# A change to a kernel

A Trainium2 kernel in raw Bass. Each change is traced through the code before it is run; then its result is given, and at the end why.

## The inputs

From the reference program:

~~~python
D_MODEL = 1024
BATCH = 1
SEQ = 256
DEPTH = 1
N_HEADS = 16
N_KV_GROUPS = 4
HEADS_PER_GROUP = N_HEADS // N_KV_GROUPS
D_QK = 96
D_V = 64
CMP_BLOCK = 32
CMP_STRIDE = 16
CMP_HIDDEN = 256
SLC_BLOCK = 64
SLC_TOPN = 16
SLC_QUERY_BLOCK = 64
WINDOW = 512
WIN_QUERY_BLOCK = 128
ATTN_SCALE = D_QK ** -0.5
FORCE_BONUS = 1e6
N_BUCKETS = 32
MAX_DISTANCE = 128
CONV_CHANNELS = D_MODEL
CONV_WIDTH = 31
PEER_HEADS = 8
PEER_NKEYS = 128
PEER_EXPERTS = PEER_NKEYS * PEER_NKEYS
PEER_DQ = 256
PEER_TOPK = 16
PEER_TOKEN_BLOCK = 128
Q_COLS = N_HEADS * D_QK
K_COLS = N_KV_GROUPS * D_QK
V_COLS = N_KV_GROUPS * D_V
NSA_GATE_COLS = 3 * N_HEADS
GLU_COLS = 2 * CONV_CHANNELS
MERGE_COLS = 2 * D_MODEL
IN_SPLITS = (Q_COLS, K_COLS, K_COLS, K_COLS, V_COLS, V_COLS, V_COLS, NSA_GATE_COLS, GLU_COLS, MERGE_COLS)
IN_COLS = sum(IN_SPLITS)
NORM_EPS = 1e-6
NEG_INF = -1e30
kernel_name = 'hybrid_nsa_conformer_peer_block'
~~~

The reference program's inputs, by name, type and shape:

~~~text
x: float32 [1, 256, 1024]
c: float32 [1, 1024]
w_ada: float32 [1, 1024, 6144]
b_ada: float32 [1, 6144]
g_pre_mix: float32 [1, 1024]
g_post_mix: float32 [1, 1024]
g_pre_ffn: float32 [1, 1024]
g_post_ffn: float32 [1, 1024]
rel_table: float32 [32, 16]
w_in: float32 [1, 1024, 7600]
cmp_w1k: float32 [1, 3072, 256]
cmp_w2k: float32 [1, 256, 96]
cmp_pos_k: float32 [1, 32, 96]
cmp_w1v: float32 [1, 2048, 256]
cmp_w2v: float32 [1, 256, 64]
cmp_pos_v: float32 [1, 32, 64]
w_attn_out: float32 [1, 1024, 1024]
conv_w: float32 [1, 31, 1, 1024]
conv_b: float32 [1, 1024]
conv_ln_g: float32 [1, 1024]
conv_ln_b: float32 [1, 1024]
w_conv_out: float32 [1, 1024, 1024]
w_out: float32 [1, 1024, 1024]
peer_wq: float32 [1, 1024, 2048]
peer_subkeys: float32 [1, 8, 2, 128, 128]
peer_u: float32 [1, 16384, 1024]
peer_v: float32 [1, 16384, 1024]
~~~

## The kernel

This version passes the check below. Parts that the changes do not touch are left out, as marked.

~~~python
from contextlib import ExitStack
import numpy as np
import concourse.bass as bass
from concourse import mybir
F32 = mybir.dt.float32
I32 = mybir.dt.int32
U32 = mybir.dt.uint32
ALU = mybir.AluOpType
ACT = mybir.ActivationFunctionType
AX = mybir.AxisListType.X
P = 128
D = 1024
DT = D // P
SEQ = 256
TT = SEQ // P
HEADS = 16
GROUPS = 4
REP = HEADS // GROUPS
DQK = 96
DV = 64
CMP_L = 32
CMP_ST = 16
NCMP = SEQ // CMP_ST - 1
NBLK = SEQ // CMP_ST
NFAR = (P - CMP_L) // CMP_ST + 1
NCG = GROUPS * NBLK - 1
HID = 256
SCALE = DQK ** -0.5
BUCKETS = 32
MAXDIST = 128
TAPS = 31
PADT = TAPS - 1
PH = 8
NK = 128
TOPK = 16
NE = PH * TOPK
REV = 2 * SEQ - 1
COPIES = 16
EPS = 1e-6
NEG = -1e30
RING = 8
ROUND = 8
CH = 4
CPT = NE // CH
HU = 1
SEG = HU * TOPK // CH
UNITS = TT * CPT // SEG
T_GLU, T_MERGE, T_QUAD, T_VC, T_V, T_CO, T_AO, T_OUT, T_WQ, TILES = 0, 16, 32, 53, 55, 63, 71, 79, 87, 103
BLK = P - DQK
EVACS = [1] * T_QUAD + [2] * (T_VC - T_QUAD) + [4] * (T_V - T_VC)
T_REV, T_W1 = 28, T_V
M_FIRST = 8
SOON, SLOTS, LATE = 9, 16, 56
DEEP = 4
C_BADA, C_GPM, C_GOM, C_GPF, C_GOF, C_CB, C_LG, C_LB, C_CW = 0, 48, 56, 64, 72, 80, 88, 96, 104
NCOLS = C_CW + TAPS * DT
VHALF = (2 * GROUPS * DV + 3 * HEADS) // 2
def row_places():
    order, place, before, seen = list(range(SOON)), [], [], {}
    for n in range(TT * NE):
        if n == LATE:
            order = list(range(SOON, SLOTS)) + order
        s = order.pop(0)
        order.append(s)
        place.append(s)
        before.append(seen.get(s, (0, -1)))
        seen[s] = (before[n][0] + 1, n)
    return place, before
PLACE, BEFORE = row_places()
def landed(n):
    return 16 * (BEFORE[n][0] + 1)
class Chain:
    def __init__(self, eng, sem):
        self.eng, self.sem, self.n, self.k = eng, sem, 0, 0
    def add(self, ins):
        ins.then_inc(self.sem, 1)
        self.k += 1
        return self.n + self.k
    def link(self, ins):
        self.eng.wait_ge(self.sem, self.add(ins))
    def enter(self, i, per):
        self.base, self.per = self.n + self.k, per
        self.n, self.k = self.base + i * per, 0
    def leave(self, times):
        assert self.k == self.per, self.k
        self.n, self.k = self.base + self.per * times, 0
def build(nc, a, out):
    ctx = ExitStack()
    with ctx:
        def sb(name, shape, dt=F32):
            return ctx.enter_context(nc.sbuf_tensor(name, shape, dt))
        def sem(name):
            return ctx.enter_context(nc.semaphore(name))
# ... lines 94 to 107 left out
        V = sb("V", [P, TT, 2 * GROUPS * DV])
        gates = sb("gates", [P, TT, 3, HEADS])
        upad = upad_.rearrange("p (j t) -> p j t", j=DT)
# ... lines 111 to 122 left out
        rows = [qf[:, v * D:(v + 1) * D] for v in range(3)] + [V[:, :, :].rearrange("p a b -> p (a b)")]
# ... lines 124 to 132 left out
        S_ = pair[:, 0:D]
        S = yf.rearrange("p (u b t) -> p u b t", u=4, b=2)
        revsb = pair[0:HEADS, 0:512]
        wide = S_.rearrange("p (j t) -> p j t", j=DT)
        junk = sc[:, 0:1024]
        tmp = pair[:, D:2 * D]
        PT = arena[:, 8:12, :].rearrange("p a b -> p (a b)").rearrange("p (u k t) -> p u k t", u=2, t=512)
        scaled = [tmp, sc[:, 1024:2048]]
# ... lines 141 to 148 left out
        cols = sb("cols", [P, NCOLS])
        mod = sb("mod", [P, 48])
# ... lines 151 to 153 left out
        shift = sb("shift", [P, DT])
        A1 = sb("A1", [P, DT])
        vec4 = sb("vec4", [P, 4, DT])
        table = sb("table", [BUCKETS + 1, HEADS])
        posk = sb("posk", [P, CMP_L])
        posv = sb("posv", [P, CMP_ST])
        w2k = sb("w2k", [P, 2, DQK])
# ... lines 161 to 171 left out
        Z = sb("Z", [P, 2, 2])
        rz = sb("rz", [P, 2, 2])
        coef = sb("coef", [P, 2, 2])
        ident = sb("ident", [P, P])
        ones = sb("ones", [P, P])
# ... lines 177 to 183 left out
        EU = SEG * CH
# ... lines 185 to 199 left out
        pb = ctx.enter_context(nc.psum_tensor("pb", [P, 8, 512], F32))
# ... lines 201 to 207 left out
        ring_used, ada_used = sem("ring_used"), sem("ada_used")
# ... lines 209 to 211 left out
        a_evac, a_v, a_gk, a_hk, a_kc, a_gv, a_hv, a_vc, a_stdc, a_z = (
            sem(n) for n in ("a_evac", "a_v", "a_gk", "a_hk", "a_kc", "a_gv", "a_hv", "a_vc", "a_stdc", "a_z"))
        p_tk, p_tv, w1v_in = sem("p_tk"), sem("p_tv"), sem("w1v_in")
        a_cexp, a_exp, a_pt, a_pct, a_row, a_h2T, a_q, a_wexp = (
            sem(n) for n in ("a_cexp", "a_exp", "a_pt", "a_pct", "a_row", "a_h2T", "a_q", "a_wexp"))
        a_s = sem("a_s")
        a_turn, a_gl, a_dg = sem("a_turn"), sem("a_gl"), sem("a_dg")
        p_rev, p_xT, p_mean, p_var, p_hk, p_kc, p_hv, p_vc = (
            sem(n) for n in ("p_rev", "p_xT", "p_mean", "p_var", "p_hk", "p_kc",
                             "p_hv", "p_vc"))
        p_cs, p_s, p_t, p_ct, p_o, p_row, p_h2T, p_sc = (
            sem(n) for n in ("p_cs", "p_s", "p_t", "p_ct", "p_o", "p_row", "p_h2T",
                             "p_sc"))
        v_chain, v_xs, v_hT, v_y, v_pos, v_sq, v_yn, v_zb = (
            sem(n) for n in ("v_chain", "v_xs", "v_hT", "v_y", "v_pos", "v_sq", "v_yn", "v_zb"))
        v_cs, v_csub, v_st, v_mx, v_m, v_row, v_x2, v_h2 = (
            sem(n) for n in ("v_cs", "v_csub", "v_st", "v_mx", "v_m", "v_row", "v_x2",
                             "v_h2"))
        v_idx, v_wsub, v_cf, v_out = sem("v_idx"), sem("v_wsub"), sem("v_cf"), sem("v_out")
        row_in = [sem(f"row_in{i}") for i in range(SLOTS)]
        v_dot, p_row_used = sem("v_dot"), sem("p_row_used")
        o_done = sem("o_done")
        rev_dram = nc.dram_tensor("rev_scratch", (HEADS, COPIES, REV), F32).ap()
        def group_of(gi):
            return divmod(gi, GROUPS)
        def evacuated(n):
            return sum(EVACS[:n + 1])
        def unit_keys(n):
            tt, g = group_of(n // REP)
            return tt, g * REP + n % REP, g, n % REP, P * (tt + 1)
        NU = TT * HEADS
        block = ctx.enter_context(nc.Block())
        @block.sync
        def _(sp):
            sp.dma_start(x[:, :, :], a["x"].rearrange("(t p) d -> p t d", p=P)).then_inc(s_x, 16)
            sp.dma_start(cact, a["c"].partition_broadcast(P)).then_inc(s_c, 16)
            sp.dma_start(cols[:, :], a["cols"]).then_inc(s_cols, 16)
            for k in range(DT):
                sp.dma_start(first_ada[2 * k], a["w_ada"][k]).then_inc(ada_in[k], 16)
# ... lines 251 to 258 left out
            def load(n):
                sp.wait_ge(ring_used, n - RING + 1)
                sp.dma_start(ring[:, n % RING, :], a["w_stream"][n]).then_inc(ring_in[n % RING], 16)
# ... lines 262 to 279 left out
        def _(g):
            g_ch = Chain(g, g_chain)
            g_ch.link(nc.gpsimd.memset(table[BUCKETS:BUCKETS + 1, :], NEG))
            nc.gpsimd.memset(eps[:, :], EPS).then_inc(g_const, 1)
            nc.gpsimd.memset(ones[:, :], 1.0 / D).then_inc(g_const, 1)
            g_ch.link(nc.gpsimd.memset(ident[:, :], 0.0))
            nc.gpsimd.affine_select(out=ident[:, :], in_=ident[:, :], compare_op=ALU.not_equal, fill=1.0, base=0,
                                    pattern=[[-1, P]], channel_multiplier=1).then_inc(g_const, 1)
            nc.gpsimd.iota(iota16[:, :], pattern=[[1, TOPK]], base=0, channel_multiplier=0,
                           allow_small_or_imprecise_dtypes=True).then_inc(g_const, 1)
            nc.gpsimd.memset(tbc[:, 0, :, NFAR:NCMP], NEG).then_inc(g_rowok, 1)
            g_ch.link(nc.gpsimd.memset(rowok[:, :], 1.0))
# ... lines 292 to 294 left out
                for k in range(8):
                    g.wait_ge(ada_used, i * 8 + k - 7)
                    g.dma_start(adaw[:, k, :], a["w_ada"][i * 8 + k]).then_inc(ada_more[k], 16)
            g.wait_ge(p_hk, 1)
            g.dma_start(w1[:, 0:CMP_ST, :], a["w1v"]).then_inc(w1v_in, 16)
            g.wait_ge(rev_out, 16)
            g.wait_ge(p_hv, 1)
            for i in range(P // COPIES):
                g.dma_start(tb[i * COPIES:(i + 1) * COPIES],
                            bass.AP(rev_dram.tensor, P - 1 - i * COPIES,
                                    [[REV - 1, COPIES], [COPIES * REV, HEADS], [1, SEQ]])).then_inc(tb_in, 16)
            g.wait_ge(p_s, NU)
            g.dma_start(subk, a["subkeys"]).then_inc(sub_in, 16)
            g.wait_ge(v_st, NU)
            g.wait_ge(v_m, DT)
            for n in range(TT * NE):
                c, e = divmod(n, CH)
                if n % (SEG * CH) == 0:
                    g.wait_ge(v_idx, n // (SEG * CH) + 1)
                if n == LATE:
                    g.wait_ge(ring_used, TILES)
                    g.wait_ge(p_sc, 2 * PH)
                if BEFORE[n][0]:
                    g.wait_ge(p_row_used, BEFORE[n][1] + 1)
# ... lines 319 to 323 left out
        def _(pe):
# ... lines 325 to 333 left out
            def column_tile(bank, tile, src, ready=None):
                w = ring[:, tile % RING, :]
                pe.wait_ge(ring_in[tile % RING], 16 * (tile // RING + 1))
                for k in range(DT):
                    if ready is not None:
                        pe.wait_ge(ready, k + 1)
                    last = mm(pb[:, bank, 0:SEQ], w[:, k * P:(k + 1) * P], src[:, k, :],
                              start=(k == 0), stop=(k == DT - 1))
                last.then_inc(ring_used, 1)
            def projection(first, last):
                for n in range(first, last):
                    pe.wait_ge(a_evac, evacuated(n - (8 if n < 12 else 4)))
                    column_tile(n % 4, n, hT)
# ... lines 347 to 356 left out
            pe.wait_ge(s_oh, 16)
            mm(pb[0:HEADS, 4, :], table[:, :], ohr, start=True, stop=True).then_inc(p_rev, 1)
            projection(13, T_V)
            def token_tile(k, tile, src, banks, width):
                w = ring[:, tile % RING, :]
                pe.wait_ge(ring_in[tile % RING], 16 * (tile // RING + 1))
                for t in range(TT):
                    for hf in range(2):
                        last = mm(pb[:, banks[t] + hf, 0:width], src[:, k, t * P:(t + 1) * P],
                                  w[:, hf * width:(hf + 1) * width], start=(k == 0), stop=(k == DT - 1))
                last.then_inc(ring_used, 1)
            pe.wait_ge(a_evac, evacuated(T_V - 1))
            for k in range(DT):
                token_tile(k, T_V + k, hT, (0, 2), VHALF)
            pe.wait_ge(v_y, 2)
            for k in range(DT):
                last = mm(pb[:, 4, 0:SEQ], ones[:, :], y[:, k, :], start=(k == 0), stop=(k == DT - 1))
            last.then_inc(p_mean, 1)
            pe.wait_ge(w1_in, 128)
            pe.wait_ge(v_pos, 4)
            for l in range(CMP_L):
# ... lines 378 to 380 left out
                if l == CMP_ST - 1:
                    last.then_inc(p_hk, 1)
            last.then_inc(p_hk, 1)
            pe.wait_ge(v_sq, 1)
            for k in range(DT):
                last = mm(pb[:, 4, SEQ:2 * SEQ], ones[:, :], upad[:, k, 0:SEQ], start=(k == 0), stop=(k == DT - 1))
            last.then_inc(p_var, 1)
            def hidden_transposed(u, bank):
                for hh in range(2):
                    last = nc.tensor.transpose(pb[:, bank, hh * 64:hh * 64 + NCG], htok[:, u, hh * P:(hh + 1) * P],
                                               ident[0:NCG, 0:NCG])
                return last
# ... lines 393 to 421 left out
            def cmp_scores(gi):
                tt, g = group_of(gi)
                if gi >= 1:
                    pe.wait_ge(v_cs, gi)
                for hh in range(REP):
                    last = mm(pb[:, 4, hh * NCMP:(hh + 1) * NCMP], qT[0:DQK, g * REP + hh, tt * P:(tt + 1) * P],
                              kcT[:, g * NBLK:g * NBLK + NCMP], start=True, stop=True)
                last.then_inc(p_cs, 1)
            def cmp_transposes(gi):
                pe.wait_ge(v_pc, gi + 1)
                if gi >= 1:
                    pe.wait_ge(a_pct, gi)
                for hh in range(REP):
                    last = nc.tensor.transpose(pb[0:NCMP, 5, hh * P:(hh + 1) * P], Sc[:, hh, :], ident[:, :])
                last.then_inc(p_ct, 1)
            def scores(n):
                tt, h, g, hh, keys = unit_keys(n)
                if n >= 2:
                    pe.wait_ge(v_st, n - 1)
                mm(pb[:, n % 2, 0:2 * keys], qT[0:DQK, h, tt * P:(tt + 1) * P], kT[0:DQK, g, 1:3, 0:keys],
                   start=True, stop=True).then_inc(p_s, 1)
            def transposes(n):
                tt, h, g, hh, keys = unit_keys(n)
                pe.wait_ge(v_p, 2 * (n + 1))
                if n >= 2:
                    pe.wait_ge(a_pt, n - 1)
                for b in range(2):
                    for kb in range(tt + 1):
                        o = (b * (tt + 1) + kb) * P
                        last = nc.tensor.transpose(pb[:, 2 + n % 2, o:o + P], S[:, n % 4, b, kb * P:(kb + 1) * P],
                                                   ident[:, :])
                last.then_inc(p_t, 1)
            def values(gi):
# ... lines 455 to 461 left out
                for b in range(2):
                    for kb in range(tt + 1):
                        last = mm(o, V[:, kb, (b * GROUPS + g) * DV:(b * GROUPS + g + 1) * DV],
                                  PT[:, gi % 2, b * (tt + 1) + kb, :], start=False, stop=(b == 1 and kb == tt))
                last.then_inc(p_o, 1)
            for n in range(NU + 3):
                if n < NU:
# ... lines 469 to 475 left out
                if n >= REP + 2 and (n - 3) % REP == REP - 1:
                    values((n - 3) // REP)
            pe.wait_ge(a_pt, NU)
            pe.wait_ge(a_pct, GROUPS * TT)
            wide_bank = (0, 1, 6, 7)
            pe.wait_ge(a_o, 2 * GROUPS * TT)
            for j in range(DT):
                if j >= 4:
                    pe.wait_ge(v_m, j - 3)
                column_tile(wide_bank[j % 4], T_AO + j, hT)
            def row(v):
                pe.wait_ge(v_row, v + 1)
                if v >= 2:
                    pe.wait_ge(a_row, v - 1)
                for j in range(DT):
                    last = mm(pb[:, 2 + 2 * (v % 2) + j // 4, (j % 4) * P:(j % 4 + 1) * P], wide[:, j, :], ident[:, :],
                              start=True, stop=True)
                last.then_inc(p_row, 1)
            for v in range(2):
                row(v)
            for k in range(DT):
                token_tile(k, T_OUT + k, y, (0, 6), 512)
            for v in range(2, 4):
                row(v)
            pe.wait_ge(v_h2, TT)
            pe.wait_ge(a_row, 4)
            for j in range(DT):
                for t in range(TT):
                    o = (j % 2) * SEQ + t * P
                    last = nc.tensor.transpose(pb[:, 2 + j // 2, o:o + P], h2[:, t, j * P:(j + 1) * P], ident[:, :])
                if j % 2:
                    last.then_inc(p_h2T, 1)
            def expert_chunk(c):
                t, i = divmod(c, CPT)
                for e in range(CH):
                    n = c * CH + e
                    pe.wait_ge(row_in[PLACE[n]], landed(n))
                    pe.wait_ge(a_dg, n + 1)
                    for hf in range(2):
                        last = mm(pb[:, 4 + 2 * t + hf, :], diag[:, c % DEEP, e, :],
                                  rowat[PLACE[n]][:, D + hf * 512:D + (hf + 1) * 512],
                                  start=(i == 0 and e == 0), stop=False, skip_group_check=True)
                    last.then_inc(p_row_used, 1)
            pe.wait_ge(a_h2T, 4)
            pe.wait_ge(sub_in, 16)
            def subkey_scores(m):
                pe.wait_ge(a_q, m + 1)
                if m >= 2:
                    pe.wait_ge(a_s, m - 1)
                for t in range(TT):
                    last = mm(pb[:, 2 + m % 2, t * NK:(t + 1) * NK], query[:, m % 4, t * P:(t + 1) * P],
                              subk[:, m, :], start=True, stop=True)
                last.then_inc(p_sc, 1)
            def query_columns(m):
                if m >= 2:
                    pe.wait_ge(a_q, m - 1)
                column_tile(m % 2, T_WQ + m, h2T)
# ... lines 533 to 548 left out
        def _(act):
# ... lines 550 to 562 left out
            def evac(n, dst, func):
                act.wait_ge(ring_used, max(n + 1, ROUND))
                fn(dst, pb[:, n if n < ROUND else n % 4, 0:SEQ], func).then_inc(a_evac, 1)
            for n in range(T_MERGE):
# ... lines 567 to 571 left out
                if n == 13:
                    act.wait_ge(p_rev, 1)
                    fn(revsb, pb[0:HEADS, 4, :], ACT.Copy).then_inc(a_rev, 1)
            for n in range(T_MERGE, T_QUAD):
                evac(n, sig[:, n - T_MERGE, :], ACT.Sigmoid)
            def head_columns(quad, i):
                if quad < GROUPS:
                    return qT[:, quad * REP + i, :]
                return kT[:, i, quad - GROUPS, :]
            for n in range(T_QUAD, T_VC):
                quad, i = divmod(n - T_QUAD, 3)
                act.wait_ge(ring_used, n + 1)
                fn(head_columns(quad, i)[0:DQK, :], pb[0:DQK, n % 4, 0:SEQ], ACT.Copy).then_inc(a_evac, 1)
                fn(head_columns(quad, 3)[i * BLK:(i + 1) * BLK, :], pb[DQK:P, n % 4, 0:SEQ], ACT.Copy).then_inc(a_evac, 1)
            for n in range(T_VC, T_V):
                act.wait_ge(ring_used, n + 1)
                for hf in range(2):
                    for to in range(2):
                        fn(vcT[to * DV:(to + 1) * DV, 2 * (n - T_VC) + hf, :], pb[hf * DV:(hf + 1) * DV, n % 4, 0:SEQ],
                           ACT.Copy).then_inc(a_evac, 1)
            act.wait_ge(ring_used, T_CO)
            for t in range(TT):
                fn(V[:, t, 0:VHALF], pb[:, 2 * t, 0:VHALF], ACT.Copy).then_inc(a_v, 1)
                fn(V[:, t, VHALF:512], pb[:, 2 * t + 1, 0:512 - VHALF], ACT.Copy).then_inc(a_v, 1)
            for t in range(TT):
                fn(gates[:, t, :, :], pb[:, 2 * t + 1, 512 - VHALF:VHALF], ACT.Sigmoid).then_inc(a_v, 1)
            act.wait_ge(p_hk, 2)
            fn(htok[:, 0, :], pb[0:NCG, 5, 0:HID], ACT.Gelu_apprx_tanh).then_inc(a_gk, 1)
            act.wait_ge(p_var, 1)
            fn(stdc[:, :], pb[:, 4, SEQ:2 * SEQ], ACT.Sqrt, bias=eps[:, :]).then_inc(a_stdc, 1)
            act.wait_ge(p_tk, 1)
            fn(hidk[:, :, 0:NCG], pb[:, 6, 0:P].rearrange("p (a b) -> p a b", a=2)[:, :, 0:NCG],
               ACT.Copy).then_inc(a_hk, 1)
            act.wait_ge(v_yn, 1)
            for j in range(DT):
                fn(y[:, j, :], y[:, j, :], ACT.Silu, scale=cols[:, C_LG + j:C_LG + j + 1],
                   bias=cols[:, C_LB + j:C_LB + j + 1]).then_inc(a_z, 1)
            act.wait_ge(p_kc, 1)
            fn(kcT[:, :], pb[0:DQK, 6, 256:256 + NCG], ACT.Copy).then_inc(a_kc, 1)
            act.wait_ge(p_hv, 1)
            fn(htok[:, 1, :], pb[0:NCG, 7, 0:HID], ACT.Gelu_apprx_tanh).then_inc(a_gv, 1)
# ... lines 613 to 617 left out
            def exps(n):
                tt, h, g, hh, keys = unit_keys(n)
                act.wait_ge(v_mx, n + 1)
                for b in range(2):
                    fn(S[:, n % 4, b, 0:keys], S[:, n % 4, b, 0:keys], ACT.Exp, bias=nm[:, n % 2, b:b + 1],
                       accum_out=Z[:, n % 2, b:b + 1]).then_inc(a_exp, 1)
            def probabilities_out(n):
                tt, h, g, hh, keys = unit_keys(n)
                gi = n // REP
                act.wait_ge(p_t, n + 1)
                if gi >= 2 and hh == 0:
                    act.wait_ge(p_o, gi - 1)
                fn(PT[:, gi % 2, 0:2 * (tt + 1), hh * P:(hh + 1) * P],
                   pb[:, 2 + n % 2, 0:2 * P * (tt + 1)].rearrange("p (k t) -> p k t", t=P), ACT.Copy).then_inc(a_pt, 1)
            def attention_out(gi):
                tt, g = group_of(gi)
                act.wait_ge(p_o, gi + 1)
                o = pb[0:DV, 6 + gi % 2, :].rearrange("p (a b t) -> p a b t", b=2, t=P)
                for odd in range(2):
                    fn(hT[odd * DV:(odd + 1) * DV, 2 * g:2 * g + 2, tt * P:(tt + 1) * P], o[:, :, odd, :],
                       ACT.Copy).then_inc(a_o, 1)
            for n in range(NU + 4):
                gi = n // REP
                if n < NU:
                    exps(n)
                    if n % REP == 0:
                        act.wait_ge(v_csub, gi + 1)
                        fn(Sc[:, :, :], Sc[:, :, :], ACT.Exp).then_inc(a_cexp, 1)
                if 2 <= n < NU + 2:
                    probabilities_out(n - 2)
                if n < NU and n % REP == 3:
                    act.wait_ge(p_ct, gi + 1)
                    if gi >= 2:
                        act.wait_ge(p_o, gi - 1)
                    fn(PcT[0:NCMP, gi % 2, :], pb[0:NCMP, 5, :], ACT.Copy).then_inc(a_pct, 1)
                if n >= REP + 3 and (n - 4) % REP == REP - 1:
                    attention_out((n - 4) // REP)
            def row(v):
                act.wait_ge(p_row, v + 1)
                fn(rows[v], pb[:, 2 + 2 * (v % 2):4 + 2 * (v % 2), :].rearrange("p a b -> p (a b)"),
                   ACT.Copy).then_inc(a_row, 1)
            for v in range(2):
                row(v)
            act.wait_ge(ring_used, T_WQ)
            act.wait_ge(p_row, 2)
            for t in range(TT):
                if t:
                    act.wait_ge(v_sc, 1)
                fn(junk, pb[:, 6 * t:6 * t + 2, :].rearrange("p a b -> p (a b)"), ACT.Square,
                   accum_out=ss[:, 2 + t:3 + t]).then_inc(a_ss, 1)
                act.wait_ge(a_ss, TT + t + 1)
            fn(std[:, 2:4], ss[:, 2:4], ACT.Sqrt, scale=1.0 / D, bias=eps[:, :]).then_inc(a_std, 1)
            for v in range(2, 4):
                row(v)
            for t in range(TT):
                act.wait_ge(v_x2, t + 1)
                fn(junk, x[:, t, :], ACT.Square, accum_out=ss[:, 4 + t:5 + t]).then_inc(a_ss, 1)
                act.wait_ge(a_ss, 2 * TT + t + 1)
            fn(std[:, 4:6], ss[:, 4:6], ACT.Sqrt, scale=1.0 / D, bias=eps[:, :]).then_inc(a_std, 1)
            for b in range(4):
                act.wait_ge(p_h2T, b + 1)
                fn(h2T[:, 2 * b:2 * b + 2, :], pb[:, 2 + b, :].rearrange("p (a t) -> p a t", a=2),
                   ACT.Copy).then_inc(a_h2T, 1)
            def unit_exp(k):
                act.wait_ge(v_wsub, k + 1)
                fn(wgt[:, SEG * k:SEG * (k + 1), :], wgt[:, SEG * k:SEG * (k + 1), :], ACT.Exp).then_inc(a_wexp, 1)
            def coefficients(c):
                b = c % DEEP
                act.wait_ge(v_dot, (c + 1) * CH)
                fn(gl[:, b, :], dot[:, b, :], ACT.Gelu_apprx_tanh).then_inc(a_gl, 1)
                act.wait_ge(v_cf, c + 1)
                if c >= DEEP:
                    act.wait_ge(p_row_used, (c - DEEP + 1) * CH)
                for s in range(CH):
                    fn(diag[:, b, s, :], ident[:, :], ACT.Copy, scale=cf[:, b, s:s + 1]).then_inc(a_dg, 1)
            def score_out(m):
                act.wait_ge(p_sc, m + 1)
                fn(ssb[:, :, m, :], pb[:, 2 + m % 2, 0:TT * NK].rearrange("p (t k) -> p t k", t=TT),
                   ACT.Copy).then_inc(a_s, 1)
            def query_out(m):
                act.wait_ge(ring_used, T_WQ + m + 1)
                fn(query[:, m % 4, :], pb[:, m % 2, 0:SEQ], ACT.Copy).then_inc(a_q, 1)
# ... lines 700 to 709 left out
            def finish_tile(t):
                act.wait_ge(p_row_used, NE * (t + 1))
                fn(junk, pb[:, 4 + 2 * t:6 + 2 * t, :].rearrange("p a b -> p (a b)"), ACT.Square,
                   accum_out=ss[:, 6 + t:7 + t]).then_inc(a_ss, 1)
                act.wait_ge(a_ss, 3 * TT + t + 1)
                fn(std[:, 6 + t:7 + t], ss[:, 6 + t:7 + t], ACT.Sqrt, scale=1.0 / D, bias=eps[:, :]).then_inc(a_std, 1)
# ... lines 716 to 728 left out
        def _(dve):
            V_ = nc.vector
            ch = Chain(dve, v_chain)
            def ada_part(i, landed, n, w=adaw):
                for s in range(8):
                    dve.wait_ge(landed[s], n * 16 + 16)
                    V_.tensor_tensor_reduce(out=w[:, s, :], in0=w[:, s, :], in1=cact, scale=1.0, scalar=0.0,
                                            op0=ALU.mult, op1=ALU.add, accum_out=modst[:, s:s + 1]
                                            ).then_inc(ada_used, 1)
                dve.wait_ge(ada_used, i * 8 + 8)
                ch.link(V_.tensor_tensor(mod[:, bass.ds(i * 8, 8)], modst[:, :], cols[:, bass.ds(i * 8 + C_BADA, 8)], ALU.add))
# ... lines 740 to 763 left out
            with dve.Fori(0, 2) as r:
# ... lines 765 to 771 left out
                for k in range(TAPS):
                    for jj in range(4):
# ... lines 774 to 778 left out
                        else:
                            dve.wait_ge(v_chain, n - 3 + (jj if k == TAPS - 1 else 0))
                            ins = V_.scalar_tensor_tensor(out=y[:, j, :], in0=upad[:, j, k:k + SEQ], scalar=w,
                                                          in1=y[:, j, :], op0=ALU.mult, op1=ALU.add)
                        if k < TAPS - 1:
                            n = ch.add(ins)
                        elif jj == 3:
                            ins.then_inc(v_y, 1)
                dve.wait_ge(v_y, r + 1)
                ada_part(r + 3, ada_more, r + 1)
            ch.leave(2)
            ada_part(5, ada_more, 3)
            ch.add(V_.tensor_tensor(vec4[:, 0, :], mod[:, 16:24], cols[:, C_GOM:C_GOM + DT], ALU.mult))
            ch.add(V_.scalar_tensor_tensor(out=vec4[:, 1, :], in0=mod[:, 32:40], scalar=1.0,
                                           in1=cols[:, C_GPF:C_GPF + DT], op0=ALU.add, op1=ALU.mult))
            ch.add(V_.tensor_copy(vec4[:, 2, :], mod[:, 24:32]))
            ch.link(V_.tensor_tensor(vec4[:, 3, :], mod[:, 40:48], cols[:, C_GOF:C_GOF + DT], ALU.mult))
            dve.wait_ge(a_evac, evacuated(T_V - 1))
            dve.wait_ge(s_small, 64)
            dve.wait_ge(v_hT, DT)
            def blocks(v):
                return v.rearrange("p (c l) -> p c l", l=CMP_ST)
            for dst, half in ((kcA, 0), (kcB, 1)):
                V_.tensor_tensor(dst[0:DQK, :].rearrange("p (g c l) -> p g c l", g=GROUPS, l=CMP_ST),
                                 kT[0:DQK, :, 0, :].rearrange("p g (c l) -> p g c l", l=CMP_ST),
                                 posk[0:DQK, half * CMP_ST:(half + 1) * CMP_ST].unsqueeze(1).unsqueeze(1).broadcast_to(
                                     (DQK, GROUPS, NBLK, CMP_ST)), ALU.add).then_inc(v_pos, 1)
            n = GROUPS * NBLK
            V_.tensor_tensor(blocks(vcAB[0:DV, :]), blocks(vcf[0:DV, :]),
                             posv[0:DV, :].unsqueeze(1).broadcast_to((DV, n, CMP_ST)), ALU.add).then_inc(v_pos, 1)
            V_.tensor_tensor(blocks(vcAB[DV:P, 0:(n - 1) * CMP_ST]), blocks(vcf[DV:P, CMP_ST:]),
                             posv[DV:P, :].unsqueeze(1).broadcast_to((DV, n - 1, CMP_ST)), ALU.add).then_inc(v_pos, 1)
            dve.wait_ge(p_mean, 1)
            ch.link(V_.tensor_tensor(y[:, :, :], y[:, :, :],
                                     pb[:, 4, 0:SEQ].unsqueeze(1).broadcast_to((P, DT, SEQ)), ALU.subtract))
            V_.tensor_tensor(upad[:, :, 0:SEQ], y[:, :, :], y[:, :, :], ALU.mult).then_inc(v_sq, 1)
            dve.wait_ge(a_stdc, 1)
            ch.link(V_.reciprocal(stdc[:, :], stdc[:, :]))
            dve.wait_ge(v_sq, 1)
            V_.tensor_tensor(y[:, :, :], y[:, :, :], stdc[:, :].unsqueeze(1).broadcast_to((P, DT, SEQ)),
                             ALU.mult).then_inc(v_yn, 1)
            dve.wait_ge(a_v, 6)
            dve.wait_ge(g_rowok, 2)
            ch.add(V_.tensor_scalar(gates[:, 0, 0, :], gates[:, 0, 0, :], rowok[:, :], None, ALU.mult))
            for j in range(DT):
                dve.wait_ge(ring_used, T_CO + j + 1)
                V_.tensor_tensor(upad[:, j, 0:SEQ], pb[:, j % 4, 0:SEQ], sig[:, DT + j, :], ALU.mult).then_inc(v_zb, 1)
            dve.wait_ge(tb_in, 16 * (P // COPIES))
            dve.wait_ge(g_rowok, 2)
# ... lines 828 to 831 left out
            def cmp_logits(gi):
                tt, g = group_of(gi)
                dve.wait_ge(p_cs, gi + 1)
                if gi >= 1:
                    dve.wait_ge(p_ct, gi)
                V_.scalar_tensor_tensor(out=Sc[:, :, :],
                                        in0=pb[:, 4, 0:REP * NCMP].rearrange("p (h n) -> p h n", h=REP),
# ... lines 839 to 844 left out
            def logits(n):
                tt, h, g, hh, keys = unit_keys(n)
                dve.wait_ge(p_s, n + 1)
                if n >= 4:
                    dve.wait_ge(p_t, n - 3)
                V_.scalar_tensor_tensor(out=S[:, n % 4, :, 0:keys],
                                        in0=pb[:, n % 2, 0:2 * keys].rearrange("p (b t) -> p b t", b=2),
                                        scalar=SCALE,
                                        in1=tb[:, h, SEQ - keys:SEQ].unsqueeze(1).broadcast_to((P, 2, keys)),
                                        op0=ALU.mult, op1=ALU.add).then_inc(v_st, 1)
            def maxima(n):
                keys = unit_keys(n)[4]
                dve.wait_ge(v_st, n + 1)
                V_.tensor_reduce(nm[:, n % 2, :], S[:, n % 4, :, 0:keys], AX, ALU.max, negate=True).then_inc(v_mx, 1)
            def shares(n):
                tt, h, g, hh, keys = unit_keys(n)
                dve.wait_ge(a_exp, 2 * (n + 1))
                ch.link(V_.reciprocal(rz[:, n % 2, :], Z[:, n % 2, :]))
                return ch.add(V_.tensor_tensor(coef[:, n % 2, :], rz[:, n % 2, :], gates[:, tt, 1:3, h], ALU.mult))
            def gated(n, ready):
                keys = unit_keys(n)[4]
                dve.wait_ge(v_chain, ready)
                for b in range(2):
                    V_.tensor_scalar(S[:, n % 4, b, 0:keys], S[:, n % 4, b, 0:keys], coef[:, n % 2, b:b + 1], None,
                                     ALU.mult).then_inc(v_p, 1)
            def cmp_gated(gi):
                tt, g = group_of(gi)
                dve.wait_ge(a_cexp, gi + 1)
                ch.link(V_.tensor_reduce(Zc[:, :], Sc[:, :, :], AX, ALU.add))
                ch.link(V_.reciprocal(rzc[:, :], Zc[:, :]))
                ch.link(V_.tensor_tensor(coefc[:, :], rzc[:, :], gates[:, tt, 0, g * REP:(g + 1) * REP], ALU.mult))
                V_.tensor_tensor(Sc[:, :, :], Sc[:, :, :], coefc[:, :].unsqueeze(2).broadcast_to((P, REP, NCMP)),
                                 ALU.mult).then_inc(v_pc, 1)
# ... lines 878 to 889 left out
                if n < NU and n % REP == 1:
                    cmp_gated(gi)
            wide_bank = (0, 1, 6, 7)
            def row(v):
                if v:
                    dve.wait_ge(p_row, v)
                else:
                    dve.wait_ge(p_t, NU)
                V_.tensor_copy(wide, vec4[:, v, :].unsqueeze(2).broadcast_to((P, DT, P))).then_inc(v_row, 1)
            row(0)
            dve.wait_ge(p_o, GROUPS * TT)
            for j in range(DT):
                dve.wait_ge(ring_used, T_AO + j + 1)
                ch.link(V_.tensor_tensor(tmp[:, 0:SEQ], pb[:, wide_bank[j % 4], 0:SEQ], sig[:, j, :], ALU.mult))
                V_.tensor_tensor(y[:, j, :], tmp[:, 0:SEQ], upad[:, j, 0:SEQ], ALU.add).then_inc(v_m, 1)
                dve.wait_ge(v_m, j + 1)
            row(1)
            for v in range(2, 4):
                row(v)
            dve.wait_ge(ring_used, T_WQ)
            dve.wait_ge(a_row, 1)
            for t in (1, 0):
                if t == 0:
                    dve.wait_ge(a_ss, TT + 1)
                V_.tensor_tensor(scaled[t], pb[:, 6 * t:6 * t + 2, :].rearrange("p a b -> p (a b)"), rows[0],
                                 ALU.mult).then_inc(v_sc, 1)
            dve.wait_ge(v_sc, 2)
            dve.wait_ge(a_std, 2)
            ch.link(V_.reciprocal(rstd[:, 2:4], std[:, 2:4]))
            for t in range(TT):
                V_.scalar_tensor_tensor(out=x[:, t, :], in0=scaled[t], scalar=rstd[:, 2 + t:3 + t], in1=x[:, t, :],
                                        op0=ALU.mult, op1=ALU.add).then_inc(v_x2, 1)
            dve.wait_ge(a_row, 4)
            for t in range(TT):
                dve.wait_ge(v_x2, t + 1)
                V_.tensor_tensor(scaled[t], x[:, t, :], rows[1], ALU.mult).then_inc(v_sc, 1)
            dve.wait_ge(v_sc, 2 + TT)
            dve.wait_ge(a_std, 3)
            ch.link(V_.reciprocal(rstd[:, 4:6], std[:, 4:6]))
            for t in range(TT):
                V_.scalar_tensor_tensor(out=h2[:, t, :], in0=scaled[t], scalar=rstd[:, 4 + t:5 + t], in1=rows[2],
                                        op0=ALU.mult, op1=ALU.add).then_inc(v_h2, 1)
            dve.wait_ge(v_h2, TT)
            def top16(n_rows, src, work, vals, idxs):
                for m in range(n_rows):
# ... lines 935 to 977 left out
            def weights(k):
                return wgt[:, SEG * k:SEG * (k + 1), :].rearrange("p a b -> p (a b)").rearrange(
                    "p (h k) -> p h k", h=HU)
            def softmax_sum(k):
                w = weights(k)
                dve.wait_ge(a_wexp, k + 1)
                ch.link(V_.tensor_reduce(wsum[:, :], w, AX, ALU.add))
                ch.link(V_.reciprocal(wsum[:, :], wsum[:, :]))
                ch.link(V_.tensor_tensor(w, w, wsum[:, :].unsqueeze(2).broadcast_to((P, HU, TOPK)), ALU.mult))
            dve.wait_ge(g_const, 4)
            def finish_tile(t):
                dve.wait_ge(a_ss, 3 * TT + t + 1)
                ch.link(V_.tensor_tensor(scaled[1], pb[:, 4 + 2 * t:6 + 2 * t, :].rearrange("p a b -> p (a b)"),
                                         rows[3], ALU.mult))
                dve.wait_ge(a_std, 4 + t)
                ch.link(V_.reciprocal(rstd[:, 6 + t:7 + t], std[:, 6 + t:7 + t]))
                V_.scalar_tensor_tensor(out=x[:, t, :], in0=scaled[1], scalar=rstd[:, 6 + t:7 + t], in1=x[:, t, :],
                                        op0=ALU.mult, op1=ALU.add).then_inc(v_out, 1)
                dve.wait_ge(v_out, t + 1)
# ... lines 997 to 1017 left out
def bucket(dist):
    exact = BUCKETS // 2
    nf = np.maximum(dist, 1).astype(np.float32)
    big = exact + (np.log(nf / np.float32(exact)) / np.float32(np.log(MAXDIST / exact)) * np.float32(BUCKETS - exact)).astype(np.int32)
    b = np.where(dist < exact, dist, np.minimum(big, BUCKETS - 1))
    return np.where(dist < 0, BUCKETS, b)
def onehot(dist):
    return (bucket(dist)[None] == np.arange(BUCKETS + 1).reshape((-1,) + (1,) * dist.ndim)).astype(np.float32)
def column_tiles(w, width):
    n = w.shape[1] // width
    t = np.zeros((n, P, DT, P), w.dtype)
    t[:, :, :, 0:width] = w.reshape(DT, P, n, width).transpose(2, 1, 0, 3)
    return t.reshape(n, P, D)
def rows128(v):
    return np.concatenate([v, np.zeros((P - v.shape[0],) + v.shape[1:], v.dtype)], axis=0)
def kernel(**inputs):
# ... lines 1034 to 1054 left out
    def col(v):
        return v.reshape(-1, P).T
    cols = np.concatenate([col(f[n][0]) for n in ("b_ada", "g_pre_mix", "g_post_mix", "g_pre_ffn", "g_post_ffn",
                                                  "conv_b", "conv_ln_g", "conv_ln_b")]
                          + [f["conv_w"][0, :, 0, :].reshape(TAPS, DT, P).transpose(2, 1, 0).reshape(P, -1)], axis=1)
# ... lines 1060 to 1078 left out
    for name, v in arrays.items():
        v = np.ascontiguousarray(v)
        feed[f"in_{name}"] = v
        aps[name] = nc.dram_tensor(f"in_{name}", v.shape, mybir.dt.from_np(v.dtype), kind="ExternalInput").ap()
    o = nc.dram_tensor("out_y", (SEQ, D), F32, kind="ExternalOutput").ap()
# ... lines 1084 to 1087 left out
~~~

## The check

Each version is built for the chip and then run in the instruction-level simulator with its race detector on. The run must end, and the outputs must be finite and agree with the reference within bounds. A version can fail by a data race, a semaphore race, a deadlock, NaN or inf, wrong values, a read of memory that it has not written, or a refusal by the build. The simulator fills memory that was never written with NaN and refuses most reads of bytes that still belong to an earlier tile.

## Change 1, to the kernel above

~~~diff
--- before.py
+++ after.py
@@ -133,7 +133,6 @@
         S_ = pair[:, 0:D]
         S = yf.rearrange("p (u b t) -> p u b t", u=4, b=2)
         revsb = pair[0:HEADS, 0:512]
-        wide = S_.rearrange("p (j t) -> p j t", j=DT)
         junk = sc[:, 0:1024]
         tmp = pair[:, D:2 * D]
         PT = arena[:, 8:12, :].rearrange("p a b -> p (a b)").rearrange("p (u k t) -> p u k t", u=2, t=512)
@@ -154,6 +153,7 @@
         shift = sb("shift", [P, DT])
         A1 = sb("A1", [P, DT])
         vec4 = sb("vec4", [P, 4, DT])
+        vrow = sb("vrow", [4 * DT, P])
         table = sb("table", [BUCKETS + 1, HEADS])
         posk = sb("posk", [P, CMP_L])
         posv = sb("posv", [P, CMP_ST])
@@ -212,26 +212,29 @@
         a_evac, a_v, a_gk, a_hk, a_kc, a_gv, a_hv, a_vc, a_stdc, a_z = (
             sem(n) for n in ("a_evac", "a_v", "a_gk", "a_hk", "a_kc", "a_gv", "a_hv", "a_vc", "a_stdc", "a_z"))
         p_tk, p_tv, w1v_in = sem("p_tk"), sem("p_tv"), sem("w1v_in")
-        a_cexp, a_exp, a_pt, a_pct, a_row, a_h2T, a_q, a_wexp = (
-            sem(n) for n in ("a_cexp", "a_exp", "a_pt", "a_pct", "a_row", "a_h2T", "a_q", "a_wexp"))
+        a_cexp, a_exp, a_pt, a_pct, a_h2T, a_q, a_wexp = (
+            sem(n) for n in ("a_cexp", "a_exp", "a_pt", "a_pct", "a_h2T", "a_q", "a_wexp"))
         a_s = sem("a_s")
         a_turn, a_gl, a_dg = sem("a_turn"), sem("a_gl"), sem("a_dg")
         p_rev, p_xT, p_mean, p_var, p_hk, p_kc, p_hv, p_vc = (
             sem(n) for n in ("p_rev", "p_xT", "p_mean", "p_var", "p_hk", "p_kc",
                              "p_hv", "p_vc"))
-        p_cs, p_s, p_t, p_ct, p_o, p_row, p_h2T, p_sc = (
-            sem(n) for n in ("p_cs", "p_s", "p_t", "p_ct", "p_o", "p_row", "p_h2T",
+        p_cs, p_s, p_t, p_ct, p_o, p_h2T, p_sc = (
+            sem(n) for n in ("p_cs", "p_s", "p_t", "p_ct", "p_o", "p_h2T",
                              "p_sc"))
         v_chain, v_xs, v_hT, v_y, v_pos, v_sq, v_yn, v_zb = (
             sem(n) for n in ("v_chain", "v_xs", "v_hT", "v_y", "v_pos", "v_sq", "v_yn", "v_zb"))
-        v_cs, v_csub, v_st, v_mx, v_m, v_row, v_x2, v_h2 = (
-            sem(n) for n in ("v_cs", "v_csub", "v_st", "v_mx", "v_m", "v_row", "v_x2",
+        v_cs, v_csub, v_st, v_mx, v_m, v_x2, v_h2 = (
+            sem(n) for n in ("v_cs", "v_csub", "v_st", "v_mx", "v_m", "v_x2",
                              "v_h2"))
         v_idx, v_wsub, v_cf, v_out = sem("v_idx"), sem("v_wsub"), sem("v_cf"), sem("v_out")
         row_in = [sem(f"row_in{i}") for i in range(SLOTS)]
         v_dot, p_row_used = sem("v_dot"), sem("p_row_used")
         o_done = sem("o_done")
+        v_vec, p_vec, a_vec, rows_out, rows_in = (sem(n) for n in ("v_vec", "p_vec", "a_vec", "rows_out", "rows_in"))
+        v_ys = sem("v_ys")
         rev_dram = nc.dram_tensor("rev_scratch", (HEADS, COPIES, REV), F32).ap()
+        rows_dram = nc.dram_tensor("rows_scratch", (4 * DT, P), F32).ap()
         def group_of(gi):
             return divmod(gi, GROUPS)
         def evacuated(n):
@@ -295,6 +298,8 @@
                 for k in range(8):
                     g.wait_ge(ada_used, i * 8 + k - 7)
                     g.dma_start(adaw[:, k, :], a["w_ada"][i * 8 + k]).then_inc(ada_more[k], 16)
+            g.wait_ge(a_vec, 1)
+            g.dma_start(rows_dram, vrow[:, :]).then_inc(rows_out, 16)
             g.wait_ge(p_hk, 1)
             g.dma_start(w1[:, 0:CMP_ST, :], a["w1v"]).then_inc(w1v_in, 16)
             g.wait_ge(rev_out, 16)
@@ -305,6 +310,12 @@
                                     [[REV - 1, COPIES], [COPIES * REV, HEADS], [1, SEQ]])).then_inc(tb_in, 16)
             g.wait_ge(p_s, NU)
             g.dma_start(subk, a["subkeys"]).then_inc(sub_in, 16)
+            g.wait_ge(rows_out, 16)
+            for v in range(4):
+                if v == 3:
+                    g.wait_ge(p_o, GROUPS * TT)
+                g.dma_start(rows[v], rows_dram[v * DT:(v + 1) * DT].rearrange("j p -> (j p)").partition_broadcast(P)
+                            ).then_inc(rows_in, 16)
             g.wait_ge(v_st, NU)
             g.wait_ge(v_m, DT)
             for n in range(TT * NE):
@@ -365,13 +376,16 @@
                         last = mm(pb[:, banks[t] + hf, 0:width], src[:, k, t * P:(t + 1) * P],
                                   w[:, hf * width:(hf + 1) * width], start=(k == 0), stop=(k == DT - 1))
                 last.then_inc(ring_used, 1)
+            pe.wait_ge(v_vec, 4)
+            nc.tensor.transpose(pb[0:4 * DT, 7, 256:256 + P], vec4[:, :, :].rearrange("p v j -> p (v j)"),
+                                ident[:, :]).then_inc(p_vec, 1)
+            pe.wait_ge(v_ys, 1)
+            mm(pb[:, 4, 0:SEQ], ones[:, :], tmp[:, 0:SEQ], start=True, stop=True).then_inc(p_mean, 1)
             pe.wait_ge(a_evac, evacuated(T_V - 1))
             for k in range(DT):
                 token_tile(k, T_V + k, hT, (0, 2), VHALF)
-            pe.wait_ge(v_y, 2)
-            for k in range(DT):
-                last = mm(pb[:, 4, 0:SEQ], ones[:, :], y[:, k, :], start=(k == 0), stop=(k == DT - 1))
-            last.then_inc(p_mean, 1)
+            pe.wait_ge(v_sq, 1)
+            mm(pb[:, 4, SEQ:2 * SEQ], ones[:, :], tmp[:, SEQ:2 * SEQ], start=True, stop=True).then_inc(p_var, 1)
             pe.wait_ge(w1_in, 128)
             pe.wait_ge(v_pos, 4)
             for l in range(CMP_L):
@@ -381,10 +395,6 @@
                 if l == CMP_ST - 1:
                     last.then_inc(p_hk, 1)
             last.then_inc(p_hk, 1)
-            pe.wait_ge(v_sq, 1)
-            for k in range(DT):
-                last = mm(pb[:, 4, SEQ:2 * SEQ], ones[:, :], upad[:, k, 0:SEQ], start=(k == 0), stop=(k == DT - 1))
-            last.then_inc(p_var, 1)
             def hidden_transposed(u, bank):
                 for hh in range(2):
                     last = nc.tensor.transpose(pb[:, bank, hh * 64:hh * 64 + NCG], htok[:, u, hh * P:(hh + 1) * P],
@@ -483,22 +493,9 @@
                 if j >= 4:
                     pe.wait_ge(v_m, j - 3)
                 column_tile(wide_bank[j % 4], T_AO + j, hT)
-            def row(v):
-                pe.wait_ge(v_row, v + 1)
-                if v >= 2:
-                    pe.wait_ge(a_row, v - 1)
-                for j in range(DT):
-                    last = mm(pb[:, 2 + 2 * (v % 2) + j // 4, (j % 4) * P:(j % 4 + 1) * P], wide[:, j, :], ident[:, :],
-                              start=True, stop=True)
-                last.then_inc(p_row, 1)
-            for v in range(2):
-                row(v)
             for k in range(DT):
                 token_tile(k, T_OUT + k, y, (0, 6), 512)
-            for v in range(2, 4):
-                row(v)
             pe.wait_ge(v_h2, TT)
-            pe.wait_ge(a_row, 4)
             for j in range(DT):
                 for t in range(TT):
                     o = (j % 2) * SEQ + t * P
@@ -589,6 +586,8 @@
                     for to in range(2):
                         fn(vcT[to * DV:(to + 1) * DV, 2 * (n - T_VC) + hf, :], pb[hf * DV:(hf + 1) * DV, n % 4, 0:SEQ],
                            ACT.Copy).then_inc(a_evac, 1)
+            act.wait_ge(p_vec, 1)
+            fn(vrow[:, :], pb[0:4 * DT, 7, 256:256 + P], ACT.Copy).then_inc(a_vec, 1)
             act.wait_ge(ring_used, T_CO)
             for t in range(TT):
                 fn(V[:, t, 0:VHALF], pb[:, 2 * t, 0:VHALF], ACT.Copy).then_inc(a_v, 1)
@@ -652,14 +651,7 @@
                     fn(PcT[0:NCMP, gi % 2, :], pb[0:NCMP, 5, :], ACT.Copy).then_inc(a_pct, 1)
                 if n >= REP + 3 and (n - 4) % REP == REP - 1:
                     attention_out((n - 4) // REP)
-            def row(v):
-                act.wait_ge(p_row, v + 1)
-                fn(rows[v], pb[:, 2 + 2 * (v % 2):4 + 2 * (v % 2), :].rearrange("p a b -> p (a b)"),
-                   ACT.Copy).then_inc(a_row, 1)
-            for v in range(2):
-                row(v)
             act.wait_ge(ring_used, T_WQ)
-            act.wait_ge(p_row, 2)
             for t in range(TT):
                 if t:
                     act.wait_ge(v_sc, 1)
@@ -667,8 +659,6 @@
                    accum_out=ss[:, 2 + t:3 + t]).then_inc(a_ss, 1)
                 act.wait_ge(a_ss, TT + t + 1)
             fn(std[:, 2:4], ss[:, 2:4], ACT.Sqrt, scale=1.0 / D, bias=eps[:, :]).then_inc(a_std, 1)
-            for v in range(2, 4):
-                row(v)
             for t in range(TT):
                 act.wait_ge(v_x2, t + 1)
                 fn(junk, x[:, t, :], ACT.Square, accum_out=ss[:, 4 + t:5 + t]).then_inc(a_ss, 1)
@@ -788,11 +778,18 @@
                 ada_part(r + 3, ada_more, r + 1)
             ch.leave(2)
             ada_part(5, ada_more, 3)
-            ch.add(V_.tensor_tensor(vec4[:, 0, :], mod[:, 16:24], cols[:, C_GOM:C_GOM + DT], ALU.mult))
-            ch.add(V_.scalar_tensor_tensor(out=vec4[:, 1, :], in0=mod[:, 32:40], scalar=1.0,
-                                           in1=cols[:, C_GPF:C_GPF + DT], op0=ALU.add, op1=ALU.mult))
-            ch.add(V_.tensor_copy(vec4[:, 2, :], mod[:, 24:32]))
-            ch.link(V_.tensor_tensor(vec4[:, 3, :], mod[:, 40:48], cols[:, C_GOF:C_GOF + DT], ALU.mult))
+            V_.tensor_tensor(vec4[:, 0, :], mod[:, 16:24], cols[:, C_GOM:C_GOM + DT], ALU.mult).then_inc(v_vec, 1)
+            V_.scalar_tensor_tensor(out=vec4[:, 1, :], in0=mod[:, 32:40], scalar=1.0,
+                                    in1=cols[:, C_GPF:C_GPF + DT], op0=ALU.add, op1=ALU.mult).then_inc(v_vec, 1)
+            V_.tensor_copy(vec4[:, 2, :], mod[:, 24:32]).then_inc(v_vec, 1)
+            V_.tensor_tensor(vec4[:, 3, :], mod[:, 40:48], cols[:, C_GOF:C_GOF + DT], ALU.mult).then_inc(v_vec, 1)
+            V_.tensor_reduce(tmp[:, 0:SEQ], y[:, :, :].rearrange("p j t -> p t j"), AX, ALU.add).then_inc(v_ys, 1)
+            dve.wait_ge(p_mean, 1)
+            ch.link(V_.tensor_tensor(y[:, :, :], y[:, :, :],
+                                     pb[:, 4, 0:SEQ].unsqueeze(1).broadcast_to((P, DT, SEQ)), ALU.subtract))
+            ch.link(V_.tensor_tensor(upad[:, :, 0:SEQ], y[:, :, :], y[:, :, :], ALU.mult))
+            V_.tensor_reduce(tmp[:, SEQ:2 * SEQ], upad[:, :, 0:SEQ].rearrange("p j t -> p t j"), AX, ALU.add
+                             ).then_inc(v_sq, 1)
             dve.wait_ge(a_evac, evacuated(T_V - 1))
             dve.wait_ge(s_small, 64)
             dve.wait_ge(v_hT, DT)
@@ -808,13 +805,8 @@
                              posv[0:DV, :].unsqueeze(1).broadcast_to((DV, n, CMP_ST)), ALU.add).then_inc(v_pos, 1)
             V_.tensor_tensor(blocks(vcAB[DV:P, 0:(n - 1) * CMP_ST]), blocks(vcf[DV:P, CMP_ST:]),
                              posv[DV:P, :].unsqueeze(1).broadcast_to((DV, n - 1, CMP_ST)), ALU.add).then_inc(v_pos, 1)
-            dve.wait_ge(p_mean, 1)
-            ch.link(V_.tensor_tensor(y[:, :, :], y[:, :, :],
-                                     pb[:, 4, 0:SEQ].unsqueeze(1).broadcast_to((P, DT, SEQ)), ALU.subtract))
-            V_.tensor_tensor(upad[:, :, 0:SEQ], y[:, :, :], y[:, :, :], ALU.mult).then_inc(v_sq, 1)
             dve.wait_ge(a_stdc, 1)
             ch.link(V_.reciprocal(stdc[:, :], stdc[:, :]))
-            dve.wait_ge(v_sq, 1)
             V_.tensor_tensor(y[:, :, :], y[:, :, :], stdc[:, :].unsqueeze(1).broadcast_to((P, DT, SEQ)),
                              ALU.mult).then_inc(v_yn, 1)
             dve.wait_ge(a_v, 6)
@@ -890,24 +882,14 @@
                 if n < NU and n % REP == 1:
                     cmp_gated(gi)
             wide_bank = (0, 1, 6, 7)
-            def row(v):
-                if v:
-                    dve.wait_ge(p_row, v)
-                else:
-                    dve.wait_ge(p_t, NU)
-                V_.tensor_copy(wide, vec4[:, v, :].unsqueeze(2).broadcast_to((P, DT, P))).then_inc(v_row, 1)
-            row(0)
             dve.wait_ge(p_o, GROUPS * TT)
             for j in range(DT):
                 dve.wait_ge(ring_used, T_AO + j + 1)
                 ch.link(V_.tensor_tensor(tmp[:, 0:SEQ], pb[:, wide_bank[j % 4], 0:SEQ], sig[:, j, :], ALU.mult))
                 V_.tensor_tensor(y[:, j, :], tmp[:, 0:SEQ], upad[:, j, 0:SEQ], ALU.add).then_inc(v_m, 1)
                 dve.wait_ge(v_m, j + 1)
-            row(1)
-            for v in range(2, 4):
-                row(v)
             dve.wait_ge(ring_used, T_WQ)
-            dve.wait_ge(a_row, 1)
+            dve.wait_ge(rows_in, 64)
             for t in (1, 0):
                 if t == 0:
                     dve.wait_ge(a_ss, TT + 1)
@@ -919,7 +901,6 @@
             for t in range(TT):
                 V_.scalar_tensor_tensor(out=x[:, t, :], in0=scaled[t], scalar=rstd[:, 2 + t:3 + t], in1=x[:, t, :],
                                         op0=ALU.mult, op1=ALU.add).then_inc(v_x2, 1)
-            dve.wait_ge(a_row, 4)
             for t in range(TT):
                 dve.wait_ge(v_x2, t + 1)
                 V_.tensor_tensor(scaled[t], x[:, t, :], rows[1], ALU.mult).then_inc(v_sc, 1)
~~~

### Trace

1. Hunks in order.
 - `wide` view removed; `vrow` [32, 128] added.
 - Semaphores `a_row`, `p_row`, `v_row` dropped; `v_vec`, `p_vec`, `a_vec`, `rows_out`, `rows_in`, `v_ys` added; DRAM `rows_scratch` [32, 128].
 - GpSimd: store of `vrow`, then four broadcast loads into `rows[0..3]`.
 - PE: transpose of `vec4` into bank 7 columns 256:384; one-matmul mean and variance in bank 4 reading `tmp`; old mean and variance loops removed; `row()` and its calls removed around the `T_AO` and `T_OUT` tiles; `a_row` wait before the `h2` transposes removed.
 - ACT: copy to `vrow`; `row()` and the `p_row` wait removed.
 - DVE: `vec4` increments `v_vec`; reductions into `tmp[:, 0:512]`; mean subtraction and square moved earlier; `row()` calls removed; `rows_in` ≥ 64 replaces the `a_row` waits.

2. Is `vrow` laid out right? The input is `vec4` as [128, 32], so the transpose gives [32, 128], row v*8+j holding partition p at column p. `rows_dram[v * DT:(v + 1) * DT]` flattened "(j p)" gives index j*128+p, and `col` puts d = j*128+p at [p, j]. The old product gave out[m, n] = vec4[n, v, j], the same row on every partition. Shapes and values agree. PE waits `v_vec` 4, and all four writers increment it.

3. Bank 7: can the transpose or ACT's read of it collide? Tile 7 was the last to use that bank in the printed projection code, and `projection` waits `evacuated(n - 4)` up to n = 54, so tile 7's copy is long complete. After the transpose PE writes bank 4, then banks 0 to 3. The value-hidden product uses bank 7 (`pb[0:NCG, 7, 0:HID]`); its weights are loaded by GpSimd after `g.wait_ge(a_vec, 1)`. Its PE code is left out, so the exact wait is not visible; nothing printed conflicts.

4. Bank 4: is the early mean matmul ahead of ACT's read of the `p_rev` result? ACT issues that read at n == 13. PE has passed `a_evac` for tile 50 by the end of `projection(13, T_V)`, and the Trainium skill's PSUM page describes ScalarE's queue as strict FIFO; the later copies come behind the `revsb` copy. The mean is read by DVE in a linked subtract, so `v_sq` follows that read, and PE writes columns 256:512 only after `v_sq` 1. Closed.

5. Does the statistic still hold? `tensor_reduce` over "p t j" sums 8 values per column into [128, 256]; `ones` is 1/1024, so one matmul gives the mean over 1024. The reduction reads `y` after `dve.wait_ge(v_y, r + 1)` with r = 1, hence both halves. Subtract and square are each linked, and the second reduction reads a completed `upad`. The multiply by `stdc` follows a linked reciprocal. `tmp[:, 0:256]` and `tmp[:, 256:512]` are written before `v_ys` and `v_sq`, which PE awaits. The allocation of `pair` is left out.

6. Is there a cycle? PE waits `v_vec` and `v_ys`; DVE needs only the ada loads and conv inputs for these, and GpSimd's ada loop precedes its `a_vec` wait. DVE then waits `p_mean`, which PE issues next. ACT waits `p_vec` after its tile 54 copy, so DVE's `a_evac` wait is already met. No cycle there.

7. Row loads: `rows[0..2]` are in `qf`, written after `p_s` 32, so the score matmuls are done. `rows[3]` overlays `V` and is written after `p_o` 8, when all value products are done. Each load follows `rows_out` 16, and DVE waits `rows_in` 64, the full total of four DMAs. Waiting for the total avoids the partial-count trap in the Trainium skill's page on DMA.

8. Which waits left with PE's `row` calls? Before, between the `T_AO` loop and the `T_OUT` loop stood `row(0)` and `row(1)`, with `pe.wait_ge(v_row, v + 1)`. DVE issued `row(1)` only after its whole j loop, each trip of which ended in `dve.wait_ge(v_m, j + 1)`. So `v_row` 2 implied `v_m` 8: every `y[:, j, :]` written and banks 0, 1, 6, 7 read out. Is anything left that says this?

9. PE by hand now. j = 0..3: tiles 71..74 into banks 0, 1, 6, 7 with no `v_m` wait. j = 4: waits `v_m` 1, writes bank 0. j = 7: `pe.wait_ge(v_m, j - 3)` is `v_m` 4, then tile 78 into bank 7. Next comes `token_tile(0, 79, y, (0, 6), 512)`, whose only wait is `ring_in[79 % 8]`. That slot's load waits `ring_used` ≥ 72, which PE reaches at its first `T_AO` tile. It then writes bank 0, 1, 6 and 7 with start=True.

10. DVE by hand. Trip j = 4 waits `ring_used` 76, then reads `pb[:, 0, 0:SEQ]` and writes `y[:, 4, :]`, raising `v_m` to 5; j = 5, 6, 7 read banks 1, 6, 7. PE demands only `v_m` 4 before tile 78 and nothing after. So `token_tile(0)` writes bank 0 with no order against DVE's j = 4 read, and bank 7 against the j = 7 read. For k = 4..7 the matmuls also read `y[:, k, :]` with no order against DVE's write of it.

11. Does another wait close this? `token_tile`'s body has only the `ring_in` wait. Part of the sync loop is left out, but the printed `load` has no `v_m` term. GpSimd's `v_m` wait is on another queue. DVE's trip j = 7 itself needs `ring_used` 79, raised by the tile immediately before `token_tile(0)`, so DVE's read of bank 7 cannot start until PE is about to overwrite it. The overlap is near certain. The Trainium skill's PSUM page says that a TensorE write and a VectorE read in one bank and quadrant collide without arbitration.

12. Remaining places. The `h2` transposes into banks 2 to 5 follow `v_h2` 2, after all attention. ACT's square of banks 0, 1, 6, 7 waits `ring_used` 87. DVE's reads wait the same plus `rows_in`. These close.

13. Weighing: the early statistics and the DMA rows look ordered. The fault is the lost `v_row` order at the start of the `T_OUT` tiles: a bank conflict and write-after-read on banks 0, 1, 6, 7, and unsynchronised reads of `y[:, 4..7, :]`. Wrong sums could follow, but the race is met first. The forecast is a data race between PE and DVE.

Verdict before the run: it fails with a data race (chance of passing: 4 in 100).

### Result

The version failed with a data race.

~~~text
PsumBankConflict: PSUM bank conflict (core 0): PE WRITE(pb) and the earlier DVE READ(pb) both use PSUM bank 0, partitions 0-31, and nothing orders them: the earlier instruction is DVE instruction #667 and engine PE is only synchronized with DVE instructions through #666.
Prior Instruction I-7800 : DVE TensorTensor wait:S[ring_used]>=76 out=[dt.float32@pair_set+1024:[[2048, 128], [1, 256]]] in=[dt.float32@pb_set:[[4096, 128], [1, 256]], dt.float32@sig_set+1024:[[4096, 128], [1, 256]]] op=AluOpType.mult  update:S[v_chain]++1
Current Instruction I-2641 :  PE Matmult wait:S[ring_in7]>=160 out=[dt.float32@pb_set:[[4096, 128], [1, 512]]] in=[dt.float32@ring_set+7168:[[8192, 128], [1, 512]], dt.float32@y_set:[[2048, 128], [1, 128]]] start_tensor_calc=True stop_tensor_calc=False tile_size=(128, 128) tile_position=(0, 0) 
~~~

## Trying a fix

Steps 8 to 10 found this fault. The DVE read waiting for `ring_used` 76 is trip j = 4 on bank 0; the PE write waiting for `ring_in7` 160 is tile 79. DVE #667 lies beyond what `v_m` 4 covers. PE needs `v_m` 8 there.

~~~diff
--- before.py
+++ after.py
@@ -494,4 +494,5 @@
                     pe.wait_ge(v_m, j - 3)
                 column_tile(wide_bank[j % 4], T_AO + j, hT)
+            pe.wait_ge(v_m, DT)
             for k in range(DT):
                 token_tile(k, T_OUT + k, y, (0, 6), 512)
~~~

`v_m` 8 follows every read of banks 0, 1, 6 and 7 and every write of `y[:, j, :]` in DVE's j loop, so the whole `T_OUT` loop is ordered. DVE needs only `ring_used` 79 for its last trip, which PE raises before the new wait, so no cycle arises. The row loads, the `h2` transposes and the later squares have their own waits. What remains is the chance of an overlap set up in left-out lines or a fault that shows only later in the run. Chance of passing: 88 in 100.

The patched version passed the check.

The run confirms that `pe.wait_ge(v_m, DT)` is enough for the check; the patched version was not run on a chip. It cures the fault: `token_tile(0)` reaches bank 7, which trip j = 7 reads. It gives up an overlap of the first `T_OUT` writes with the last DVE trips. "every read of banks 0, 1, 6 and 7" is too wide: ACT's squares and DVE's `scaled` products read them later, after `ring_used` 87.

## Why change 1 failed

The rule that decides the case is that two engines may not use one PSUM bank and quadrant unordered; it comes from the message and the PSUM page. Before the change, `pe.wait_ge(v_row, v + 1)` in `row(1)` protected these lines, because DVE issued that row behind its whole j loop.

The result on a chip could be wrong if the two accesses overlap in time: that page says such a collision raises `PSUM_COLLISION` and colliding reads mostly return wrong data. Matmuls could also read stale `y`.

The trace in hindsight. The forecast of the change's result was right, and steps 8 to 10 decided it. The recounted 72, 76 and 79 hold.

Step 11's "near certain" is a timing claim that nothing shown supports: `token_tile(0)` writes banks 0, 1 and 6 before bank 7, and the message reports a missing order, not an overlap in time.

Step 3 (PE's value-hidden code) and step 5 (`pair`'s allocation) say they touch left-out lines. Step 7 rests on the unprinted aliasing of `qf` and the unprinted place of the last `cmp_scores`.

The patched version keeps the DMA rows and the early statistics and passed, so the check accepts what steps 2 to 7 examined. Its one wait also orders the reads of `y[:, 4..7, :]`, the second half of what step 10 found.

To carry over. When a change deletes a block that sat between two loops on one engine, list what its waits implied through the other engine's program order, and check that the next loop's operands and PSUM banks are still ordered without them.
